# A change to a kernel

A Trainium2 kernel in Tile for eight cores. Each change is traced through the code before it is run; then its result is given, and at the end why.

## The inputs

From the reference program:

~~~python
D_MODEL = 1024
BATCH = 1
SEQ = 2048
DEPTH = 1
HG_HEADS = 8
HG_DK = 128
HG_DV = D_MODEL // HG_HEADS
HG_CHUNK = 64
RET_HEADS = 8
RET_DV = D_MODEL // RET_HEADS
RET_DK = RET_DV // 2
RET_CHUNK = 128
ROPE_BASE = 10000.0
EPS = 1e-6
HG_Q = HG_HEADS * HG_DK
HG_V = HG_HEADS * HG_DV
RET_Q = RET_HEADS * RET_DK
RET_V = RET_HEADS * RET_DV
SPLITS = [HG_Q, HG_Q, HG_V, HG_V, RET_Q, RET_Q, RET_V, RET_V, D_MODEL, D_MODEL]
D_IN = sum(SPLITS)
kernel_name = "hybrid_hgrn2_retention_gated_block"
_drawn_inputs = setup_float32
def setup_float32(seed: int = 0) -> dict:
    key = jax.random.key(0)
    ks = jax.random.split(key, 12)
    f32 = jnp.float32
    x = jax.random.normal(ks[0], (BATCH, SEQ, D_MODEL), f32)
    c = jax.random.normal(ks[1], (BATCH, D_MODEL), f32)
    norm_g = 1.0 + 0.05 * jax.random.normal(ks[2], (DEPTH, D_MODEL), f32)
    w_ada = 0.5 * D_MODEL ** -0.5 * jax.random.normal(ks[3], (DEPTH, D_MODEL, 3 * D_MODEL), f32)
    b_ada = 0.02 * jax.random.normal(ks[4], (DEPTH, 3 * D_MODEL), f32)
    w_in = D_MODEL ** -0.5 * jax.random.normal(ks[5], (DEPTH, D_MODEL, D_IN), f32)
    hg_lb_logits = 0.5 * jax.random.normal(ks[6], (DEPTH + 1, HG_Q), f32)
    hg_norm_g = 1.0 + 0.05 * jax.random.normal(ks[7], (DEPTH, HG_V), f32)
    ret_norm_g = 1.0 + 0.05 * jax.random.normal(ks[8], (DEPTH, RET_V), f32)
    w_out = D_MODEL ** -0.5 * jax.random.normal(ks[9], (DEPTH, D_MODEL, D_MODEL), f32)
    final_g = 1.0 + 0.05 * jax.random.normal(ks[10], (D_MODEL,), f32)
    return {"x": x, "c": c, "norm_g": norm_g, "w_ada": w_ada, "b_ada": b_ada,
            "w_in": w_in, "hg_lb_logits": hg_lb_logits, "hg_norm_g": hg_norm_g,
            "ret_norm_g": ret_norm_g, "w_out": w_out, "final_g": final_g}
def setup_float32(seed=0):
    import zlib
    import numpy as np
    out = dict(_drawn_inputs(seed))
    spreads = {}
    factors = {'norm_g': 4.096, 'b_ada': 3.833, 'hg_lb_logits': 8.0, 'hg_norm_g': 8.0, 'ret_norm_g': 8.0}
    for name, (base, spread) in spreads.items():
        noise = np.random.default_rng([zlib.crc32(name.encode()), seed]).standard_normal(out[name].shape)
        drawn = base * np.exp(spread * noise) if base else spread * noise
        out[name] = __import__('jax').numpy.asarray(drawn.astype(out[name].dtype))
    for name, factor in factors.items():
        out[name] = (out[name] * factor).astype(out[name].dtype)
    return out
def setup_inputs():
    return {k: jnp.asarray(v).astype(jnp.bfloat16) for k, v in setup_float32(0).items()}
~~~

## The kernel

This version passes the check below.

~~~python
import numpy as np
import ml_dtypes
import concourse.bass as bass
from concourse import mybir
BF = mybir.dt.bfloat16
F32 = mybir.dt.float32
U16 = mybir.dt.uint16
A = mybir.AluOpType
AF = mybir.ActivationFunctionType
D, L, P = 1024, 2048, 128
NB, CB = 4, 4
EPS = 1e-6
GROUP = [list(range(8))]
LEVELS = (1, 2, 4, 8, 16, 32, 64)
def input_shard_spec():
    return {"c": (None, ("core_a", "core_b", "hbm")), "w_ada": (None, ("core_a", "core_b", "hbm"), None)}
def _tables():
    pos = np.arange(L, dtype=np.float64)
    inv = 1.0 / (10000.0 ** np.linspace(0.0, 1.0, 32))
    ang = pos[:, None] * inv[None, :]
    cs = np.stack([np.cos(ang), np.sin(ang)])
    cs = cs.reshape(2, 16, P, 32).transpose(2, 0, 1, 3)
    rot = np.zeros((8, P, 2, 16, 2, 32))
    gam = np.zeros((8, P, 1), np.float32)
    i = np.arange(P, dtype=np.float64)
    for h in range(8):
        g = 1.0 - 2.0 ** (-5.0 - h)
        rot[h, :, :, :, 0, :] = cs * (g ** (i + 1))[:, None, None, None]
        rot[h, :, :, :, 1, :] = cs * (g ** -(i + 1) * 64.0 ** -0.5)[:, None, None, None]
        gam[h] = g ** 128
    s = np.arange(P)[:, None]
    masks = np.zeros((P, 7 * 64 + P + P), np.uint16)
    for li, c in enumerate(LEVELS):
        t = np.array([u for u in range(P) if (u // c) % 2 == 1])[None, :]
        masks[:, li * 64:(li + 1) * 64] = (s // (2 * c) == t // (2 * c)) & ((s // c) % 2 == 0)
    masks[:, 448:448 + P] = np.eye(P)
    masks[:, 448 + P:] = s <= np.arange(P)[None, :]
    return (rot.reshape(8, P, 2048).astype(ml_dtypes.bfloat16), gam, masks,
            np.eye(P).astype(ml_dtypes.bfloat16))
def kernel(tc, ins, outs):
    nc = tc.nc
    ET = mybir.EngineType
    with tc.manual_schedule(engines={ET.PE, ET.DVE, ET.Activation, ET.Pool, ET.SP}):
        _kernel(tc, nc, ins, outs[0])
def _kernel(tc, nc, ins, out):
    V, S, G, T = nc.vector, nc.scalar, nc.gpsimd, nc.tensor
    rot_np, gam_np, mask_np, eye_np = _tables()
    rot_d = nc.inline_tensor(rot_np, name="rot_tab")
    gam_d = nc.inline_tensor(gam_np, name="gam_tab")
    mask_d = nc.inline_tensor(mask_np, name="mask_tab")
    eye_d = nc.inline_tensor(eye_np, name="eye_tab")
    with tc.sbuf_pool(name="const", bufs=1) as cp, \
            tc.sbuf_pool(name="work", bufs=2) as wp, \
            tc.psum_pool(name="psum", bufs=2) as pp:
        def ptile(tag, shape=(P, 512), dt=F32, bufs=2):
            return pp.tile(list(shape), dt, tag=tag, name=tag, bufs=bufs)
        def const(name, shape, dt=BF):
            return cp.tile(list(shape), dt, name=name)
        eye = const("eye", [P, P])
        rows = const("rows", [42, P])
        xt = [const(f"xt{j}", [P, D]) for j in range(2)]
        wada = const("wada", [P, 3 * D])
        W = const("W", [P, 8, 1152])
        wout = const("wout", [P, 8, D])
        rot = const("rot", [P, 2, 16, 64])
        gam = const("gam", [P, 1], F32)
        masks = const("masks", [P, 704], U16)
        gnrm = const("gnrm", [P, 2, P])
        fing = const("fing", [P, D])
        mhalf = const("mhalf", [P, 16], F32)
        ones = const("ones", [P, P])
        warm = const("warm", [P, 512])
        mall = const("mall", [P, 8, 16], F32)
        gall = const("gall", [P, 8, 8], F32)
        hTp = [const(f"hTp{j}", [P, 2, 8, 8, 64]) for j in range(2)]
        hT = [hTp[b // 2][:, b % 2] for b in range(NB)]
        mrecv = [const(f"mrecv{j}", [P, 8, P]) for j in range(2)]
        orecv = [const(f"orecv{j}", [P, 8, D]) for j in range(2)]
        csl32 = const("csl32", [P, 3], F32)
        csl = const("csl", [P, 1])
        ccol = const("ccol", [P, 1])
        S.dma_start(out=ccol[:], in_=ins["c"].rearrange("o p -> p o"))
        V.memset(mhalf[:], -0.5)
        S.activation(csl32[:, 2:3], mhalf[:, 0:1], AF.Sigmoid)
        S.dma_start(out=wada[:, 0:2048], in_=ins["w_ada"][0, :, 0:2048])
        pid = nc.sync.partition_id()
        SP = nc.sync
        def load_x(j, h):
            SP.dma_start(out=xt[j][64 * h:64 * h + 64, :],
                         in_=ins["x"][0, bass.ds(pid * 64 + 512 * (2 * j + h), 64), :])
        wi = ins["w_in"][0].rearrange("(k p) n -> p k n", p=P)
        def loadw(dst, src, n):
            SP.dma_start(out=W[:, :, dst:dst + n], in_=wi[:, :, bass.ds(pid * n + src, n)])
        def hold(ap):
            V.memset(ap, 0.0)
        load_x(0, 0)
        load_x(0, 1)
        SP.dma_start(out=eye[:], in_=eye_d[:, :])
        loadw(128, 1024, 128)
        SP.dma_start(out=rows[0:24, :], in_=ins["b_ada"].rearrange("o (k p) -> (o k) p", p=P))
        SP.dma_start(out=rows[24:32, :], in_=ins["norm_g"].rearrange("o (k p) -> (o k) p", p=P))
        SP.dma_start(out=rows[32:34, :], in_=ins["hg_lb_logits"][:, bass.ds(pid * 128, 128)])
        SP.dma_start(out=rows[34:42, :], in_=ins["final_g"].rearrange("(k p) -> k p", p=P))
        loadw(0, 0, 128)
        loadw(256, 2048, 128)
        SP.dma_start(out=wada[:, 2048:3072], in_=ins["w_ada"][0, :, 2048:3072])
        V.memset(warm[:], 0.0)
        V.memset(ones[:], 1.0)
        def dummy(n):
            pw = ptile("st", bufs=1)
            for _ in range(n):
                T.matmul(pw[:], ones[:], warm[:], start=True, stop=True)
        dummy(8)
        S.activation(csl32[:, 0:1], ccol[:], AF.Sigmoid)
        V.tensor_tensor(csl[:], ccol[:], csl32[:, 0:1], A.mult)
        mpart = const("mpart", [P, 24], F32)
        amod = const("amod", [P, 24], F32)
        gate = const("gate", [P, D])
        snd = [const(f"snd{b}", [P, 8, 64]) for b in range(NB)]
        xsq = const("xsq", [P, D])
        xn = [const(f"xn{j}", [P, D]) for j in range(2)]
        xr = const("xr", [P, 8], F32)
        pt = ptile("tr", (P, 1024), BF, 1)
        cc_box = tc.collective(replica_groups=GROUP, sems=15, stream="all",
                               shared_outs=[mall[:], gall[:]] + hT + [t[:] for t in mrecv] + [t[:] for t in orecv])
        cc = cc_box.__enter__()
        def bcast(i, dst, src, pat, kw="repeat"):
            inc = cc.remote_dma_broadcast_einops(dst, src, remote_sem=cc.sems[i], **{kw: pat})
            cc.wait_inc(cc.sems[i], inc, acquire=[dst])
        RP, HP, AP_ = "R p f -> S p R f", "R p k f -> S p k R f", "R p S f -> S p R f"
        pm = ptile("proj")
        for n in range(16):
            T.matmul(pm[:, n:n + 1], wada[:, 128 * n:128 * n + 128], csl[:], start=True, stop=True)
        V.tensor_copy(mpart[:, 0:16], pm[:, 0:16])
        dummy(9)
        bcast(0, mall[:], mpart[:, 0:16], RP)
        def xnorm(j):
            S.activation(xsq[:, 0:640], xt[j][:, 0:640], AF.Square, accum_out=xr[:, 4 * j:4 * j + 1])
            V.tensor_tensor(xsq[:, 640:1024], xt[j][:, 640:1024], xt[j][:, 640:1024], A.mult)
            V.tensor_reduce(xr[:, 4 * j + 1:4 * j + 2], xsq[:, 640:1024], mybir.AxisListType.X, A.add)
        def xscale(j):
            G.tensor_tensor(xr[:, 4 * j + 2:4 * j + 3], xr[:, 4 * j:4 * j + 1], xr[:, 4 * j + 1:4 * j + 2], A.add)
            G.tensor_scalar(xr[:, 4 * j + 2:4 * j + 3], xr[:, 4 * j + 2:4 * j + 3], 1.0 / D, EPS, A.mult, A.add)
            G.tensor_tensor(xr[:, 4 * j + 3:4 * j + 4], xr[:, 4 * j + 2:4 * j + 3], mhalf[:, 0:1], A.pow)
        def xmul(j):
            for h in range(2):
                V.tensor_scalar(xn[j][:, 512 * h:512 * h + 512], xt[j][:, 512 * h:512 * h + 512], xr[:, 4 * j + 3:4 * j + 4], None, A.mult)
        def xtrans(j):
            res = []
            for g in range(2):
                px = ptile("lev", (P, 512), BF)
                for k in range(4):
                    T.transpose(px[:, 128 * k:128 * k + 128], xn[j][:, 512 * g + 128 * k:512 * g + 128 * k + 128], eye[:])
                res.append(px[:].rearrange("p (k h i) -> p k h i", k=4, h=2))
            return res
        cols = const("cols", [P, 42], F32)
        lb = const("lb", [P, 4], F32)
        xnorm(0)
        xscale(0)
        T.transpose(pt[:, 0:42], rows[:], eye[0:42, 0:42])
        V.tensor_copy(cols[:], pt[:, 0:42])
        xmul(0)
        px0 = xtrans(0)
        V.tensor_copy(snd[0][:, 0:4], px0[0][:, :, 0, :])
        bcast(1, hT[0][:, 0:4], snd[0][:, 0:4], HP)
        S.copy(snd[0][:, 4:8], px0[1][:, :, 0, :])
        bcast(2, hT[0][:, 4:8], snd[0][:, 4:8], HP)
        V.tensor_reduce(amod[:, 0:16], mall[:].rearrange("p r f -> p f r"), mybir.AxisListType.X, A.add)
        V.tensor_tensor(amod[:, 0:16], amod[:, 0:16], cols[:, 0:16], A.add)
        V.scalar_tensor_tensor(amod[:, 8:16], amod[:, 8:16], 1.0, cols[:, 24:32], A.add, A.mult)
        for g in range(2):
            S.copy(snd[1][:, 4 * g:4 * g + 4], px0[g][:, :, 1, :])
        hold(W[0:1, 0, 384:385])
        loadw(384, 4096, 64)
        loadw(448, 4608, 64)
        loadw(512, 5120, 128)
        load_x(1, 0)
        load_x(1, 1)
        SP.dma_start(out=masks[:], in_=mask_d[:, :])
        V.tensor_tensor(lb[:, 0:1], cols[:, 32:33], cols[:, 33:34], A.subtract)
        S.activation(lb[:, 1:2], lb[:, 0:1], AF.Sigmoid)
        S.activation(lb[:, 2:3], lb[:, 0:1], AF.Sigmoid, scale=-1.0)
        G.tensor_scalar(lb[:, 3:4], lb[:, 2:3], -1.0, None, A.mult)
        pmg = ptile("o")
        for n in range(8):
            T.matmul(pmg[:, n:n + 1], wada[:, 2048 + 128 * n:2176 + 128 * n], csl[:], start=True, stop=True)
        dummy(8)
        def half(c):
            return slice(64 * (c % 2), 64 * (c % 2) + 64)
        Rbs = [const(f"Rbs{i}", [P, CB, P]) for i in range(2)]
        kTp = const("kTp", [P, CB, P])
        G.memset(kTp[:], 0.0)
        for i in range(2):
            G.memset(Rbs[i][:], 0.0)
        Asb = [const(f"Asb{i}", [P, CB, P]) for i in range(2)]
        qkr = [const(f"qkr{i}", [P, 2, 2, 2, 64]) for i in range(2)]
        for i in range(2):
            G.memset(Asb[i][:], 0.0)
        ofin = [const(f"ofin{j}", [P, D]) for j in range(2)]
        pending = []
        def defer(n, fn):
            pending.append([n, fn])
        def tick():
            for it in pending:
                it[0] -= 1
            ready = [it for it in pending if it[0] <= 0]
            pending[:] = [it for it in pending if it[0] > 0]
            for _, fn in ready:
                fn()
        def flush():
            while pending:
                tick()
        st = [dict() for _ in range(NB)]
        def projT(b, col):
            ps = ptile("proj")
            o4 = ps[:].rearrange("p (r i c) -> p c r i", r=2, c=CB)
            for k in range(8):
                T.matmul(o4, W[:, k, col:col + 128],
                         hT[b][:, k].rearrange("p (c r) i -> p c r i", r=2), start=(k == 0), stop=(k == 7))
                if k == 3:
                    tick()
                    yield None
            tick()
            yield ps
        def projN(b, c, lo, hi):
            ps = ptile("proj")
            for k in range(8):
                T.matmul(ps[:, 0:hi - lo], hT[b][:, k].rearrange("p r i -> p (r i)")[:, 128 * c:128 * c + 128],
                         W[:, k, lo:hi], start=(k == 0), stop=(k == 7))
                if k == 3:
                    tick()
                    yield None
            tick()
            yield ps
        def gen_qf(b):
            d = st[b]
            for ps in projT(b, 128):
                if ps is None:
                    yield
            sg = wp.tile([P, 512], F32, name="sg", bufs=1)
            S.activation(sg[:], ps[:], AF.Sigmoid)
            d["f"] = f = wp.tile([P, P, CB], F32, name="f")
            d["kk"] = kk = wp.tile([P, P, CB], BF, name="kk")
            d["Tf"] = Tf = [f[:]]
            d["Tb"] = Tb = []
            G.tensor_scalar(f[:].rearrange("p t c -> p (t c)"), sg[:], lb[:, 2:3], lb[:, 1:2], A.mult, A.add)
            n = P
            for _ in range(7):
                n //= 2
                tf = wp.tile([P, n, CB], F32, name=f"tf{n}", bufs=(2 if n == 1 else 1))
                pr = Tf[-1].rearrange("p (n two) c -> p n two c", two=2)
                G.tensor_tensor(tf[:], pr[:, :, 0, :], pr[:, :, 1, :], A.mult)
                Tf.append(tf[:])
            defer(1, lambda: V.tensor_scalar(kk[:].rearrange("p t c -> p (t c)"), sg[:], lb[:, 3:4], lb[:, 2:3], A.mult, A.add))
            def tbcopy(i):
                def go():
                    tb = wp.tile([P, P >> i, CB], BF, name=f"tb{P >> i}")
                    S.copy(tb[:], Tf[i])
                    Tb.append(tb[:])
                return go
            for i in range(7):
                defer(2 + i, tbcopy(i))
            yield
            for ps in projT(b, 0):
                if ps is None:
                    yield
            sq = wp.tile([P, 512], BF, name="sq", bufs=1)
            S.activation(sq[:], ps[:], AF.Sigmoid)
            d["q"] = q = wp.tile([P, P, CB], BF, name="q")
            defer(1, lambda: V.tensor_tensor(q[:].rearrange("p t c -> p (t c)"), ps[:], sq[:], A.mult))
            yield
        def gen_v(b):
            d = st[b]
            d["vv"] = vv = wp.tile([P, CB, 384], BF, name="vv")
            m1 = wp.tile([P, CB, 2, 2, 32], BF, name="m1", bufs=1)
            m2 = wp.tile([P, CB, 2, 2, 32], BF, name="m2", bufs=1)
            qkr_ = qkr[b % 2]
            qk = vv[:, :, 128:256].rearrange("p c (a h d) -> p c a h d", a=2, h=2)
            def rotary(c0):
                cc = slice(c0, c0 + 2)
                for hh in range(2):
                    cs = [rot[:, w, CB * b + c0:CB * b + c0 + 2, :].rearrange("p c (a d) -> p c a d", a=2) for w in range(2)]
                    G.tensor_tensor(m1[:, cc, :, hh, :], qk[:, cc, :, hh, :], cs[0], A.mult)
                    G.tensor_tensor(m2[:, cc, :, hh, :], qk[:, cc, :, hh, :], cs[1], A.mult)
                rv_ = qkr_[:, c0 // 2].rearrange("p a c (h d) -> p c a h d", h=2)
                G.tensor_tensor(rv_[:, :, :, 0, :], m1[:, cc, :, 0, :], m2[:, cc, :, 1, :], A.subtract)
                G.tensor_tensor(rv_[:, :, :, 1, :], m1[:, cc, :, 1, :], m2[:, cc, :, 0, :], A.add)
            for c in range(CB):
                for ps in projN(b, c, 256, 640):
                    if ps is None:
                        yield
                S.copy(vv[:, c, :], ps[:, 0:384])
                if c % 2:
                    rotary(c - 1)
                yield
        def gen_g(b):
            d = st[b]
            sz = wp.tile([P, CB, 512], BF, name="sz", bufs=1)
            zz = wp.tile([P, CB, 256], BF, name="zz", bufs=1)
            d["gg"] = gg = wp.tile([P, CB, 256], BF, name="gg")
            def mult_z(c, ps):
                return lambda: V.tensor_tensor(zz[:, c, :], ps[:, 0:256], sz[:, c, 0:256], A.mult)
            def mult_g(c):
                cc = slice(c - 1, c + 1)
                return lambda: V.tensor_tensor(gg[:, cc], zz[:, cc], sz[:, cc, 256:512], A.mult)
            for c in range(CB):
                if b == NB - 1 and c == 3:
                    flush()
                    gated(b, 0)
                    defer(2, lambda: trans_m(b, (0,)))
                for ps in projN(b, c, 640, 1152):
                    if ps is None:
                        yield
                S.activation(sz[:, c, :], ps[:], AF.Sigmoid)
                defer(1, mult_z(c, ps))
                if c % 2:
                    cc = slice(c - 1, c + 1)
                    G.tensor_tensor(sz[:, cc, 256:512], sz[:, cc, 256:512],
                                    gnrm[:].rearrange("p a e -> p (a e)").unsqueeze(1).to_broadcast([P, 2, 256]), A.mult)
                    defer(3, mult_g(c))
                yield
        def gen_att(b):
            d = st[b]
            q, kk, Tf, Tb = d["q"], d["kk"], d["Tf"], d["Tb"]
            qf = q[:].rearrange("p t c -> p (t c)")
            Ab = Asb[b % 2]
            qkr_ = qkr[b % 2]
            qT = wp.tile([P, 2, P], BF, name="qT", bufs=1)
            sc = wp.tile([P, CB, P], BF, name="sc", bufs=1)
            kt = wp.tile([P, CB, P], BF, name="kt", bufs=1)
            def ret_t():
                pq = ptile("tr", (P, 1024), BF, 1)
                for g in range(4):
                    T.transpose(pq[:, 128 * g:128 * g + 128], qkr_[:, g // 2, g % 2].rearrange("p c d -> p (c d)"), eye[:])
                pv = pq[:, 0:512].rearrange("p (n a t) -> p a n t", n=2, a=2)
                S.copy(qT[:], pv[:, 0])
                for c in range(2):
                    S.copy(kTp[half(c)].rearrange("p (n two) t -> p two n t", two=2)[:, c], pv[half(c), 1])
            def ret_s():
                pscr = ptile("lev")
                for c in range(CB):
                    T.matmul(pscr[:, 128 * c:128 * c + 128], kTp[:, c, :], qT[:, c // 2, :], start=True, stop=True)
                V.tensor_tensor(sc[:], pscr[:].rearrange("p (c t) -> p c t", c=CB),
                                masks[:, 576:704].unsqueeze(1).to_broadcast([P, CB, P]), A.mult)
            def ret_u():
                pst = ptile("st", bufs=1)
                for c in range(CB):
                    T.matmul(pst[half(c), 128 * c:128 * c + 128], qkr_[:, c // 2, 1, c % 2, :], d["vv"][:, c, 256:384], start=True, stop=True)
                d["R"] = Rn = wp.tile([P, CB, P], F32, name="Rn")
                d["Rb"] = Rb = Rbs[b % 2]
                for c in range(CB):
                    prev = Rn[half(c), c - 1] if c else (st[b - 1]["R"][half(c), CB - 1] if b else None)
                    new = pst[half(c), 128 * c:128 * c + 128]
                    if prev is None:
                        V.tensor_copy(Rn[half(c + 1), 0], new)
                    else:
                        V.scalar_tensor_tensor(Rn[half(c + 1), c], prev, gam[half(c)], new, A.mult, A.add)
                for c in range(2):
                    S.activation(Rb[half(c + 1)].rearrange("p (n two) t -> p two n t", two=2)[:, c],
                                 Rn[half(c + 1)].rearrange("p (n two) t -> p two n t", two=2)[:, c], AF.Copy, scale=gam[half(c + 1)])
            def intra(lhs, vo):
                po = ptile("o")
                for c in range(CB):
                    T.matmul(po[:, 128 * c:128 * c + 128], lhs(c), d["vv"][:, c, vo:vo + 128], start=(c == 0), stop=False,
                             skip_group_check=True)
                return po
            def inter(po, lhs, key):
                for c in range(CB):
                    if b or c:
                        T.matmul(po[:, 128 * c:128 * c + 128], lhs(c), d[key][:, c - 1] if c else st[b - 1][key][:, CB - 1],
                                 start=False, stop=(c == CB - 1), skip_group_check=True)
            def norms(a, po, step=CB):
                for c0 in range(0, CB, step):
                    cs = slice(c0, c0 + step)
                    for c in range(c0, c0 + step):
                        S.activation(junk[:], po[:, 128 * c:128 * c + 128], AF.Square, accum_out=ss[:, a, c:c + 1])
                    G.tensor_scalar(ss[:, a, cs], ss[:, a, cs], 1.0 / P, EPS, A.mult, A.add)
                    G.tensor_tensor(rs[:, a, cs], ss[:, a, cs], mhalf[:, 0:step], A.pow)
            ss = wp.tile([P, 2, CB], F32, name="ss")
            d["rs"] = rs = wp.tile([P, 2, CB], F32, name="rs")
            junk = wp.tile([P, P], BF, name="junk")
            d["m_"] = wp.tile([P, 2, CB, P], BF, name="m_")
            pd = ptile("lev")
            for c in range(CB):
                T.matmul(pd[:, 128 * c:128 * c + 128], kk[:, :, c], q[:, :, c], start=True, stop=True)
            V.tensor_tensor(qf, qf, Tb[0].rearrange("p t c -> p (t c)"), A.mult)
            V.copy_predicated(Ab[:], masks[:, 448:576].unsqueeze(1).to_broadcast([P, CB, P]),
                              pd[:].rearrange("p (c t) -> p c t", c=CB))
            yield 1
            for li, c2 in enumerate(LEVELS):
                qv = q[:].rearrange("p (n two w) c -> p n two w c", two=2, w=c2)
                kv = kk[:].rearrange("p (n two w) c -> p n two w c", two=2, w=c2)
                nb = 64 // c2
                pl_ = ptile("lev")
                for c in range(CB):
                    T.matmul(pl_[:, 64 * c:64 * c + 64].rearrange("p (n w) -> p n w", w=c2),
                             kk[:, :, c], qv[:, :, 1, :, c], start=True, stop=True)
                tbv = Tb[li].rearrange("p (n two) c -> p n two c", two=2)
                for dst, src in ((qv[:, :, 1], tbv[:, :, 0, :]), (kv[:, :, 0], tbv[:, :, 1, :])):
                    V.tensor_tensor(dst, dst, src.unsqueeze(2).to_broadcast([P, nb, c2, CB]), A.mult)
                Av = Ab[:].rearrange("p c (n two w) -> p c n two w", two=2, w=c2)
                if c2 == 64 or c2 == 1:
                    ov = Av[:, :, 0, 1, :] if c2 == 64 else Av[:, :, :, 1, 0]
                    V.copy_predicated(ov, masks[:, 64 * li:64 * li + 64].unsqueeze(1).to_broadcast([P, CB, 64]),
                                      pl_[:, 0:256].rearrange("p (c t) -> p c t", c=CB))
                else:
                    V.copy_predicated(
                        Av[:, :, :, 1, :],
                        masks[:, 64 * li:64 * li + 64].rearrange("p (n w) -> p n w", w=c2).unsqueeze(1).to_broadcast([P, CB, nb, c2]),
                        pl_[:, 0:256].rearrange("p (c n w) -> p c n w", c=CB, w=c2))
                yield 1
                if b and 2 <= li < 5:
                    if li < 4:
                        gated(b - 1, li - 2)
                    else:
                        trans_m(b - 1, (0, 1))
                        send_m(b - 1)
            pk = ptile("tr", (P, 1024), BF, 1)
            for c in range(CB):
                T.transpose(pk[:, 128 * c:128 * c + 128], kk[:, :, c], eye[:])
            S.copy(kt[:].rearrange("p c d -> p (c d)"), pk[:, 0:512])
            yield 1
            ret_t()
            yield 1
            pst = ptile("st", bufs=1)
            for c in range(CB):
                T.matmul(pst[:, 128 * c:128 * c + 128], kt[:, c, :], d["vv"][:, c, 0:128], start=True, stop=True)
            d["S"] = Sn = wp.tile([P, CB, P], F32, name="Sn")
            d["Sb"] = Sb = wp.tile([P, CB, P], BF, name="Sb")
            for c in range(CB - (b == NB - 1)):
                prev = Sn[:, c - 1] if c else (st[b - 1]["S"][:, CB - 1] if b else None)
                if prev is None:
                    V.tensor_copy(Sn[:, 0], pst[:, 0:128])
                else:
                    V.scalar_tensor_tensor(Sn[:, c], prev, Tf[7][:, 0, c:c + 1], pst[:, 128 * c:128 * c + 128], A.mult, A.add)
            S.copy(Sb[:, 0:CB - 1], Sn[:, 0:CB - 1])
            if b < NB - 1:
                S.copy(Sb[:, CB - 1], Sn[:, CB - 1])
            yield 1
            poA = intra(lambda c: Ab[:, c, :], 0)
            ret_s()
            yield 1.5
            inter(poA, lambda c: q[:, :, c], "Sb")
            ret_u()
            yield 1
            norms(0, poA, 2)
            yield 1
            poB = intra(lambda c: sc[:, c, :], 256)
            yield 0.5
            inter(poB, lambda c: qT[:, c // 2, :], "Rb")
            norms(1, poB, 2)
            yield 1
            d["po"] = (poA, poB)
        def gated(b, h):
            d = st[b]
            m_ = d["m_"]
            for a in range(2):
                for c in (2 * h, 2 * h + 1):
                    V.scalar_tensor_tensor(m_[:, a, c, :], d["po"][a][:, 128 * c:128 * c + 128], d["rs"][:, a, c:c + 1],
                                           d["gg"][:, c, 128 * a:128 * a + 128], A.mult, A.mult)
            V.tensor_tensor(m_[:, 0, 2 * h:2 * h + 2], m_[:, 0, 2 * h:2 * h + 2], m_[:, 1, 2 * h:2 * h + 2], A.add)
        def trans_m(b, hs):
            d = st[b]
            if "mT" not in d:
                d["mT"] = wp.tile([P, 512], BF, name="mT")
            cs = [2 * h + i for h in hs for i in range(2)]
            lo, hi = 128 * cs[0], 128 * cs[-1] + 128
            pmt = ptile("tr", (P, 1024), BF, 1) if hs[0] == 0 else ptile("lev", (P, 512), BF)
            for c in cs:
                T.transpose(pmt[:, 128 * c:128 * c + 128], d["m_"][:, 0, c, :], eye[:])
            S.copy(d["mT"][:, lo:hi], pmt[:, lo:hi])
        def send_m(b):
            mdst = mrecv[b // 2][:, :, 64 * (b % 2):64 * (b % 2) + 64]
            bcast(7 + b, mdst, st[b]["mT"][:].rearrange("p (s f) -> p s f", s=8), AP_, "rearrange")
        def fin_state(blocks, sem):
            j = blocks[0] // 2
            lo, hi = 64 * (blocks[0] % 2), 64 * (blocks[-1] % 2) + 64
            return dict(j=j, lo=lo, hi=hi, blocks=blocks, sem=sem, of=ofin[j], orv=orecv[j][lo:hi],
                        fs=wp.tile([P, 4], F32, name="fs", bufs=3), py=[None, None])
        def fin_mm(F):
            j, hi = F["j"], F["hi"]
            for hh in range(2):
                F["py"][hh] = py = ptile("proj")
                T.matmul(py[0:hi], eye[:, 0:hi], xt[j][:, 512 * hh:512 * hh + 512], start=True, stop=False)
                for k in range(8):
                    T.matmul(py[0:hi], mrecv[j][:, k, 0:hi], wout[:, k, 512 * hh:512 * hh + 512], start=False, stop=(k == 7))
                    if k == 3:
                        tick()
                        yield None
                tick()
                yield hh
        def fin_sq(F, hh):
            lo, hi = F["lo"], F["hi"]
            junk = wp.tile([P, 512], BF, name="fj", bufs=1)
            S.activation(junk[lo:hi], F["py"][hh][lo:hi], AF.Square, accum_out=F["fs"][lo:hi, hh:hh + 1])
        def fin_rstd(F, E):
            lo, hi, fs = F["lo"], F["hi"], F["fs"]
            E.tensor_tensor(fs[lo:hi, 2:3], fs[lo:hi, 0:1], fs[lo:hi, 1:2], A.add)
            E.tensor_scalar(fs[lo:hi, 2:3], fs[lo:hi, 2:3], 1.0 / D, EPS, A.mult, A.add)
            G.tensor_tensor(fs[lo:hi, 3:4], fs[lo:hi, 2:3], mhalf[lo:hi, 0:1], A.pow)
        def fin_send(F):
            lo, hi, j = F["lo"], F["hi"], F["j"]
            bcast(F["sem"], F["orv"], F["of"][lo:hi], RP)
            for b in F["blocks"]:
                SP.dma_start(out=out[0, 512 * b:512 * b + 512, :].rearrange("(r i) d -> i r d", i=64),
                             in_=orecv[j][64 * (b % 2):64 * (b % 2) + 64, :, :])
        class FinT:
            def __init__(self, b):
                self.b, self.lo = b, 64 * (b % 2)
                self.of, self.orv = ofin[1][self.lo:self.lo + 64], orecv[1][self.lo:self.lo + 64]
                self.fs = wp.tile([P, 2], F32, name="fsT")
            def resid(self):
                lo = self.lo
                self.py = ptile("proj")
                for n in range(8):
                    T.matmul(self.py[:, 64 * n:64 * n + 64], xt[1][lo:lo + 64, 128 * n:128 * n + 128], eye[lo:lo + 64, lo:lo + 64],
                             start=(n == 0), stop=False, skip_group_check=True)
            def mm(self, n):
                for k in range(8):
                    T.matmul(self.py[:, 64 * n:64 * n + 64], wout[:, k, 128 * n:128 * n + 128],
                             mrecv[1][:, k, self.lo:self.lo + 64], start=False, stop=(k == 7), skip_group_check=True)
            def evict(self):
                self.sq = wp.tile([P, 8, 64], BF, name="sqT", bufs=1)
                self.yg = wp.tile([P, 8, 64], BF, name="ygT", bufs=1)
                S.activation(self.sq[:].rearrange("p n t -> p (n t)"), self.py[:], AF.Square)
                V.tensor_tensor(self.yg[:], self.py[:].rearrange("p (n t) -> p n t", n=8),
                                cols[:, 34:42].unsqueeze(2).to_broadcast([P, 8, 64]), A.mult)
            def rstd(self):
                ps = ptile("st", bufs=1)
                for n in range(8):
                    T.matmul(ps[self.lo:self.lo + 64, 0:1], self.sq[:, n, :], ones[:, 0:1], start=(n == 0), stop=(n == 7))
                V.tensor_scalar(self.fs[self.lo:self.lo + 64, 0:1], ps[self.lo:self.lo + 64, 0:1], 1.0 / D, EPS, A.mult, A.add)
                G.tensor_tensor(self.fs[self.lo:self.lo + 64, 1:2], self.fs[self.lo:self.lo + 64, 0:1], mhalf[self.lo:self.lo + 64, 0:1], A.pow)
            def trans(self):
                self.pt = ptile("tr", (P, 1024), BF, 1)
                for n in range(8):
                    T.transpose(self.pt[self.lo:self.lo + 64, 128 * n:128 * n + 128], self.yg[:, n, :], eye[:])
            def scale(self):
                V.tensor_scalar(self.of[:, 0:512], self.pt[self.lo:self.lo + 64, 0:512], self.fs[self.lo:self.lo + 64, 1:2], None, A.mult)
                S.activation(self.of[:, 512:1024], self.pt[self.lo:self.lo + 64, 512:1024], AF.Copy, scale=self.fs[self.lo:self.lo + 64, 1:2])
            def send(self, sem, lo=0, hi=D):
                bcast(sem, self.orv[:, :, lo:hi], self.of[:, lo:hi], RP)
            def store(self, lo=0, hi=D):
                SP.dma_start(out=out[0, 512 * self.b:512 * self.b + 512, lo:hi].rearrange("(r i) d -> i r d", i=64),
                             in_=self.orv[:, :, lo:hi])
        def gen_finT(F):
            F.resid()
            for n in range(8):
                F.mm(n)
                if n % 2:
                    tick()
                    yield
            F.evict()
            defer(2, F.rstd)
            defer(2, F.trans)
            defer(3, lambda: (F.scale(), F.send(12), F.store()))
        def gen_fin_early(blocks, sem):
            F = fin_state(blocks, sem)
            lo, hi, of = F["lo"], F["hi"], F["of"]
            yb = wp.tile([P, D], F32, name="yb", bufs=1)
            for hh in fin_mm(F):
                if hh is not None:
                    fin_sq(F, hh)
                    S.copy(yb[lo:hi, 512 * hh:512 * hh + 512], F["py"][hh][lo:hi])
                yield
            fin_rstd(F, G)
            def scale(hh):
                cs = slice(512 * hh, 512 * hh + 512)
                return lambda: S.activation(of[lo:hi, cs], yb[lo:hi, cs], AF.Copy, scale=F["fs"][lo:hi, 3:4])
            def finish():
                V.tensor_tensor(of[lo:hi], of[lo:hi], fing[lo:hi], A.mult)
                fin_send(F)
            defer(2, scale(0))
            defer(2, scale(1))
            defer(3, finish)
        def run(*gens):
            for g in gens:
                for _ in g:
                    pass
            flush()
        def chain(*gens):
            for g in gens:
                yield from g
        def merge(a, b, scale=1.0):
            acc = 0.5
            for w in a:
                acc += w * scale
                if acc < 1.0:
                    tick()
                while acc >= 1.0:
                    if next(b, tick) is tick:
                        tick()
                    acc -= 1.0
            for _ in b:
                pass
            flush()
        def att_all():
            for b, r in enumerate((1.25, 1.25, 1.5, 1.1)):
                for w in gen_att(b):
                    yield w * r
        for k in range(8):
            if k % 3 == 2:
                S.activation(hT[0][:, k], hT[0][:, k], AF.Identity, bias=amod[:, k:k + 1], scale=amod[:, 8 + k:9 + k])
            else:
                V.tensor_scalar(hT[0][:, k], hT[0][:, k], amod[:, 8 + k:9 + k], amod[:, k:k + 1], A.mult, A.add)
        def affine(b):
            for k in range(8):
                V.tensor_scalar(snd[b][:, k, :], snd[b][:, k, :], amod[:, 8 + k:9 + k], amod[:, k:k + 1], A.mult, A.add)
            bcast(b + 2, hT[b], snd[b][:], HP)
        affine(1)
        hold(W[0:1, 0, 640:641])
        SP.dma_start(out=rot[:].rearrange("p a b c -> p (a b c)"), in_=rot_d[bass.ds(pid, 1), :, :].rearrange("o p f -> (o p) f"))
        SP.dma_start(out=gam[:], in_=gam_d[bass.ds(pid, 1), :, :].rearrange("o p f -> (o p) f"))
        loadw(640, 3072, 128)
        loadw(768, 6144, 128)
        loadw(896, 7168, 128)
        loadw(1024, 8192, 128)
        SP.dma_start(out=gnrm[:, 0, :], in_=ins["hg_norm_g"][:, bass.ds(pid * 128, 128)].to_broadcast([P, P]))
        SP.dma_start(out=gnrm[:, 1, :], in_=ins["ret_norm_g"][:, bass.ds(pid * 128, 128)].to_broadcast([P, P]))
        SP.dma_start(out=wout[:], in_=ins["w_out"][0].rearrange("(k p) n -> p k n", p=P))
        SP.dma_start(out=fing[:], in_=ins["final_g"].rearrange("(o n) -> o n", o=1).to_broadcast([P, D]))
        V.tensor_copy(mpart[:, 16:24], pmg[:, 0:8])
        bcast(6, gall[:], mpart[:, 16:24], RP)
        def gen_x1():
            yield
            yield
            yield
            xnorm(1)
            xscale(1)
            yield
            yield
            yield
            V.tensor_reduce(amod[:, 16:24], gall[:].rearrange("p r f -> p f r"), mybir.AxisListType.X, A.add)
            V.tensor_tensor(amod[:, 16:24], amod[:, 16:24], cols[:, 16:24], A.add)
            xmul(1)
            yield
            yield
            px1 = xtrans(1)
            for g in range(2):
                for h in range(2):
                    S.copy(snd[2 + h][:, 4 * g:4 * g + 4], px1[g][:, :, h, :])
            yield
            yield
            affine(2)
            affine(3)
        def gen_gate():
            dg = xsq[:].rearrange("p (k e) -> p k e", k=8)
            for k in range(8):
                V.tensor_scalar(dg[:, k], eye[:], amod[:, 16 + k:17 + k], None, A.mult)
                if k % 2:
                    yield
            yield
            yield
            for h in range(2):
                pg = ptile("o")
                for k in range(4):
                    T.matmul(pg[:, 128 * k:128 * k + 128], ones[:], dg[:, 4 * h + k], start=True, stop=True)
                S.copy(gate[:, 512 * h:512 * h + 512], pg[:])
        def both(a, b):
            for _ in a:
                next(b, None)
                yield
            for _ in b:
                yield
        run(gen_qf(0))
        def gen_wout():
            for k in range(8):
                V.tensor_tensor(wout[:, k, :], wout[:, k, :], gate[:], A.mult)
                yield
                yield
        F2, F3 = FinT(2), FinT(3)
        merge(att_all(), chain(
            both(chain(gen_v(0), gen_qf(1), gen_g(0)), chain(gen_x1(), gen_gate())),
            both(chain(gen_v(1), gen_qf(2), gen_g(1)), gen_wout()),
            chain(gen_v(2), gen_qf(3), gen_fin_early([0, 1], 11), gen_g(2)),
            chain(gen_v(3), gen_finT(F2), gen_g(3))))
        gated(3, 1)
        dummy(8)
        trans_m(3, (1,))
        send_m(3)
        dummy(6)
        F3.resid()
        for n in range(8):
            F3.mm(n)
        F3.evict()
        F3.rstd()
        F3.trans()
        F3.scale()
        for hh in range(2):
            F3.send(13 + hh, 512 * hh, 512 * hh + 512)
        for hh in range(2):
            F3.store(512 * hh, 512 * hh + 512)
        cc_box.__exit__(None, None, None)
~~~

## The check

Each version is built for the chip and then run in the instruction-level simulator with its race detector on. The run must end, and the outputs must be finite and agree with the reference within bounds. A version can fail by a data race, a semaphore race, a deadlock, NaN or inf, wrong values, a read of memory that it has not written, or a refusal by the build. The simulator fills memory that was never written with NaN and refuses most reads of bytes that still belong to an earlier tile. Tile gives a tile its slot at its first write; tiles of one tag take their slots in the order in which the code first writes them, while other ready work may be reordered; a deadlock over slots is found when the kernel is built. The race detector takes semaphore waits and drains, with what follows from them, as order. Queue order serves between TensorE's matmuls and transposes, except in the row-tile case below; on another engine it does not order a compute instruction's write after an earlier compute instruction's read, whatever the distance. It also counts as data races, when nothing orders them, two engines on one PSUM bank and 32-partition quadrant, reads included; two matmuls from different row tiles of one tiling mode into one bank and quadrant; and two Pool instructions in which different Q7 cores both read or both write the same 16 partitions, the cores being counted from each operand's start partition. A wait on an engine's compute instruction covers its earlier compute instructions. Most reads of SBUF or PSUM bytes last written under another tensor's name are refused, padding included.

## Change 1, to the kernel above

~~~diff
--- before.py
+++ after.py
@@ -307,7 +307,6 @@
                 if b == NB - 1 and c == 3:
                     flush()
                     gated(b, 0)
-                    defer(2, lambda: trans_m(b, (0,)))
                 for ps in projN(b, c, 640, 1152):
                     if ps is None:
                         yield
@@ -315,7 +314,7 @@
                 defer(1, mult_z(c, ps))
                 if c % 2:
                     cc = slice(c - 1, c + 1)
-                    G.tensor_tensor(sz[:, cc, 256:512], sz[:, cc, 256:512],
+                    (V if b == NB - 1 and c == 3 else G).tensor_tensor(sz[:, cc, 256:512], sz[:, cc, 256:512],
                                     gnrm[:].rearrange("p a e -> p (a e)").unsqueeze(1).to_broadcast([P, 2, 256]), A.mult)
                     defer(3, mult_g(c))
                 yield
@@ -409,7 +408,7 @@
                         masks[:, 64 * li:64 * li + 64].rearrange("p (n w) -> p n w", w=c2).unsqueeze(1).to_broadcast([P, CB, nb, c2]),
                         pl_[:, 0:256].rearrange("p (c n w) -> p c n w", c=CB, w=c2))
                 yield 1
-                if b and 2 <= li < 5:
+                if b and li in (2, 3, 5):
                     if li < 4:
                         gated(b - 1, li - 2)
                     else:
@@ -419,8 +418,6 @@
             for c in range(CB):
                 T.transpose(pk[:, 128 * c:128 * c + 128], kk[:, :, c], eye[:])
             S.copy(kt[:].rearrange("p c d -> p (c d)"), pk[:, 0:512])
-            yield 1
-            ret_t()
             yield 1
             pst = ptile("st", bufs=1)
             for c in range(CB):
@@ -438,12 +435,14 @@
                 S.copy(Sb[:, CB - 1], Sn[:, CB - 1])
             yield 1
             poA = intra(lambda c: Ab[:, c, :], 0)
-            ret_s()
+            ret_t()
             yield 1.5
             inter(poA, lambda c: q[:, :, c], "Sb")
+            ret_s()
+            yield 1
+            norms(0, poA, 2)
             ret_u()
             yield 1
-            norms(0, poA, 2)
             yield 1
             poB = intra(lambda c: sc[:, c, :], 256)
             yield 0.5
@@ -595,7 +594,8 @@
                 pass
             flush()
         def att_all():
-            for b, r in enumerate((1.25, 1.25, 1.5, 1.1)):
+            yield 3
+            for b, r in enumerate((1.25, 1.25, 1.5, 0.9)):
                 for w in gen_att(b):
                     yield w * r
         for k in range(8):
@@ -664,16 +664,22 @@
                 yield
         run(gen_qf(0))
         def gen_wout():
+            for _ in range(8):
+                yield
             for k in range(8):
                 V.tensor_tensor(wout[:, k, :], wout[:, k, :], gate[:], A.mult)
                 yield
                 yield
+                if k == 4:
+                    for _ in range(8):
+                        yield
         F2, F3 = FinT(2), FinT(3)
         merge(att_all(), chain(
             both(chain(gen_v(0), gen_qf(1), gen_g(0)), chain(gen_x1(), gen_gate())),
-            both(chain(gen_v(1), gen_qf(2), gen_g(1)), gen_wout()),
-            chain(gen_v(2), gen_qf(3), gen_fin_early([0, 1], 11), gen_g(2)),
+            both(chain(gen_v(1), gen_qf(2), gen_g(1), gen_v(2), gen_qf(3)), gen_wout()),
+            chain(gen_fin_early([0, 1], 11), gen_g(2)),
             chain(gen_v(3), gen_finT(F2), gen_g(3))))
+        trans_m(3, (0,))
         gated(3, 1)
         dummy(8)
         trans_m(3, (1,))
~~~

### Trace

1. Hunks in order.
 - gen_g: the deferred `trans_m(b, (0,))` is removed; in block 3 at c=3 the gnrm product on `sz` moves from Pool to VectorE.
 - gen_att: the transposing and sending of block b-1's m moves from li 4 to li 5 (tag "tr", tile mT, `mrecv`, semaphore 6+b).
 - gen_att: `ret_t` (tag "tr", qT, kTp) moves after poA's intra, `ret_s` ("lev", sc) after inter, and `norms(0)` before `ret_u` ("st", Rn, Rbs).
 - att_all: a leading `yield 3`, and block 3's ratio goes from 1.1 to 0.9.
 - gen_wout: 16 more yields; v(2) and qf(3) move into its `both`.
 - After the merge: `trans_m(3, (0,))`.

2. Stream length. projT and projN each yield once at k==3 and once at the end, and each generator adds no more than that. So gen_v is 8 steps, gen_qf 4, gen_g 8, gen_fin_early 4, gen_finT 4.
 - Segment 1 is v0 1–8, qf1 9–12, g0 13–20.
 - Segment 2 is v1 21–28, qf2 29–32, g1 33–40, v2 41–48, qf3 49–52.
 - Segment 3 is fin_early 53–56, g2 57–64.
 - Segment 4 is v3 65–72, finT 73–76, g3 77–84.
 gen_wout yields 8+16+8 = 32 times, equal to segment 2's 32, so no extra step appears. Its products fall on its calls 9, 11, 13, 15, 17, 27, 29, 31; the last is step 51, before fin_early reads `wout` at 53. `gate` is written at step 17, before call 9 (step 29).

3. Attention clock. Block weights: 8 up to li 6, then 1+1+1.5+1+1+1+0.5+1 = 8, total 16, as before. With `acc = 0.5` and the leading 3, block 0 starts with 3 steps done, block 1 at clock 23.5, block 2 at 43.5, block 3 at 67.5.

4. Do the inputs of each block exist in time? qf1 (9–12) and its deferred Tb copies, the last 8 ticks after step 10, precede block 1 at 23. qf2 precedes 43, qf3 precedes 67. The values vv: block 0 needs them near step 14 (v0 done at 8), block 2 near 57 (v2 done at 48), block 3 at 75 (v3 done at 72). These close on the counts.

5. Slots of "o" (2 buffers). poA of block 0 is emitted at clock 3.5+10·1.25 = 16.0; gen_gate's two pg tiles come in step 17; poB at about clock 21.6. Could pg starve? pg0 takes the slot pmg gave up, `S.copy(gate[...], pg[:])` follows it directly, and pg1 reuses that slot. The order poA, pg0, pg1, poB is unchanged, so no cycle over "o" is seen.

6. Slots of "tr" (1 buffer). pk, pq and pmt are each read by copies straight after being written. F2.trans and F2.scale are separate deferrals: evict in step 77, trans on the tick of step 78, scale on that of step 79. Block 3's ret_t is emitted after step 76; between 78 and 79 only `norms` and `ret_u` are emitted, using "st". No "tr" tile intervenes.

7. Moved ret_t, ret_s, ret_u. qT and kTp are written in ret_t before ret_s reads them, sc before poB's intra, and Rb in ret_u before poB's inter. `rs` for a=0 is written before gated. The VectorE multiply has all operands in SBUF at partition 0, bf16, which is legal.

8. The moved send is the next question: is `mrecv` filled before the final matmuls read it? Block 2 clock from 43.5 at 1.5 per yield:
 - pd 45.0 (45 steps), li0 46.5 (46), li1 48.0 (48), li2 49.5 (49), then gated(1,0)
 - li3 51.0 (51), then gated(1,1); li4 52.5 (52); li5 54.0 (54)
 - only then `trans_m(b - 1, (0, 1))` and `send_m(b - 1)`.
 All of these are exact binary numbers, so 54 steps have been emitted. In the old version block 2 began at 40.5 and the send came at li4, clock 49.5, ahead of step 53.

9. Steps 53 and 54 are `fin_mm` for blocks [0, 1], lo=0, hi=128: `T.matmul(py[0:hi], mrecv[j][:, k, 0:hi], wout[...])` with j=0, k 0–3 in step 53 and 4–7 in step 54. Columns 0:64 came from send_m(0) at clock 23.5+8.75 = 32.25. Columns 64:128 are written only by `bcast(7 + b, mdst, ...)` with b=1, emitted afterwards, and so is its `cc.wait_inc(..., acquire=[dst])`.

10. Could anything else order or fill them? `mrecv` is a const tile with no memset. The schedule is manual for all five engines, so TensorE meets the matmuls first. The transposes feeding mT for block 1 come later on the same in-order queue (the Trainium skill's TensorE page has MATMULs start and complete in program order). So this core's own slice of `mrecv[0][:, own, 64:128]` cannot have been written when its matmul reads it. All eight cores run the same order. The read is certain on every schedule.

11. Same question for block 3, clock 67.5 at 0.9: the fifth yield lands at 72.0, where rounding may leave 71 steps; the seventh, after li5, lands at 73.8, 73 steps. send_m(2) follows step 73, in which `F.resid()`, `F.mm(0)` and `F.mm(1)` already read `mrecv[1][:, k, 0:64]`. Those bytes are unwritten too: a second fault of the same kind.

12. Block 3's tail: attention ends with about 81 steps done, so gated(3,0) at step 83 finds po and rs, and mult_g(1) has run. `trans_m(3, (0,))` after the merge precedes `trans_m(3, (1,))` and send_m(3), which closes that removal.

13. Weighing: the earliest certain fault is step 53's matmul reading columns 64:128 of mrecv[0] before any write. The same misplacement lets remote writes land unordered with those reads (a data race), and NaN would spread from there, but the unwritten read comes first. The forecast is a failure by a read of never-written memory.

Verdict before the run: it reads memory that it has not written, or goes out of bounds (chance of passing: 4 in 100).

### Result

The version read memory that it had not written, or went out of bounds.

~~~text
concourse.bass_interp.WorkerFailure: Worker process crashed during simulation: 2 (exit code 1), 4 (exit code 1), 5 (exit code 1), 6 (exit code 1), 8 (exit code 1)
Worker 2 raised RuntimeError: Attempt to read data for sbuf tensor mrecv0_124 (id: 25) accessed memory that's partially uninitialized
(The other workers' errors are in this exception's `raised`, and on stderr.)
~~~

## Trying a fix

Trace steps 8 to 10 found this fault: `mrecv0_124` is `mrecv[0]`, and "partially uninitialized" fits its unwritten columns 64:128. Worker 2 raises the error; workers 4, 5, 6 and 8 are listed as crashed too. Sending at `li` 4 also mends the same slip in step 11.

~~~diff
--- before.py
+++ after.py
@@ -409,5 +409,5 @@
                         pl_[:, 0:256].rearrange("p (c n w) -> p c n w", c=CB, w=c2))
                 yield 1
-                if b and li in (2, 3, 5):
+                if b and li in (2, 3, 4):
                     if li < 4:
                         gated(b - 1, li - 2)
~~~

Block 2 passes `li` 4 at clock 52.5, so `send_m(1)` follows step 52 and precedes the matmuls of step 53. Block 3 passes it at 72.9, so `send_m(2)` precedes step 73. Rounding near 72.0 does not alter that. `gg`, `rs` and the "tr" slot are ready at both places. The margin is under one step, and a fault hidden in the moved retention code remains the main risk, but its slot orders recount cleanly. Chance of passing: 90 in 100.

The patched version passed the check.

The run confirms that sending at `li` 4 passes the check; it does not show the second fault of step 11 separately, and the patched version was not run on a chip. The patch cures the fault, since both sends now precede their readers in the code. It gives up only the later transposes and send. Dropping `yield 3` and keeping `li` 5 would be another place, which no run tried: the sends would fall at clocks 51 and 70.8. No run tested each of the remaining hunks alone.

## Why change 1 failed

The deciding rule comes from the tools' source: `cc.wait_inc` as called in this kernel only declares a count, and this core's later reads and writes of its `acquire` buffer wait for it. A read earlier in the code does not wait for it.

Before the change, code order protected these reads: the kernel sent after `li` 4 at clock 49.5, with 49 steps emitted.

A chip would be harmed too (not run), by the in-order matmuls of step 10.

The trace in hindsight. Steps 8 to 10 decided it, and their counts hold. The first result settles the unwritten read of `mrecv0`. Step 11's second fault also recounts: clock 73.8, hence 73 steps, while `F.resid()`, `F.mm(0)` and `F.mm(1)` fall in step 73. That step is wrong in one detail: `F.resid()` reads `xt[1]` and `eye`, and only the two `F.mm` calls read `mrecv[1]`. No run reported it, and the patched version does not have it, since `send_m(2)` there comes at clock 72.9, after 72 steps. The race and the NaN of step 13 were not reported by any run.

To carry over. When a change delays a send or shifts the pacing between two merged instruction streams, count the steps emitted before the send and before the first read of its destination, since `cc.wait_inc` protects only accesses that come later in the code.
